# A change to a kernel

A Trainium2 kernel in raw Bass. Each change is traced through the code before it is run; then its result is given, and at the end why.

## The inputs

From the reference program:

~~~python
D_MODEL = 1024
BATCH = 1
SEQ = 1024
DEPTH = 1
POOL_WINDOWS = (2, 4, 8, 16)
POOL_GROUPS = len(POOL_WINDOWS)
POOL_WIDTH = D_MODEL
POOL_GROUP_DIM = POOL_WIDTH // POOL_GROUPS
SSM_EXPAND = 2
SSM_INNER = SSM_EXPAND * D_MODEL
SSM_HEAD_DIM = 64
SSM_HEADS = SSM_INNER // SSM_HEAD_DIM
SSM_GROUPS = 8
SSM_HEADS_PER_GROUP = SSM_HEADS // SSM_GROUPS
SSM_STATE = 128
SSM_CONV = 4
SSM_CHUNK = 128
SSM_CONV_DIM = SSM_INNER + 2 * SSM_GROUPS * SSM_STATE
SSM_NORM_GROUP = SSM_INNER // SSM_GROUPS
N_BRANCHES = 2
SPLITS = (
    POOL_WIDTH,
    POOL_WIDTH + SSM_INNER,
    POOL_WIDTH + SSM_INNER + SSM_CONV_DIM,
    POOL_WIDTH + SSM_INNER + SSM_CONV_DIM + SSM_HEADS,
    POOL_WIDTH + SSM_INNER + SSM_CONV_DIM + SSM_HEADS + D_MODEL,
)
IN_COLS = POOL_WIDTH + SSM_INNER + SSM_CONV_DIM + SSM_HEADS + N_BRANCHES * D_MODEL
PEER_HEADS = 8
PEER_KEYS = 128
PEER_EXPERTS = PEER_KEYS * PEER_KEYS
PEER_QUERY = 256
PEER_HALF = PEER_QUERY // 2
PEER_TOPK = 16
def setup_inputs(seed: int = 0) -> dict:
    key = jax.random.key(seed)
    ks = jax.random.split(key, 20)
    f32 = jnp.float32
    nrm = lambda k, shape, scale: jax.random.normal(k, shape, f32) * scale
    dt0 = jnp.exp(jax.random.uniform(ks[6], (DEPTH, SSM_HEADS), f32)
                  * (math.log(0.1) - math.log(0.001)) + math.log(0.001))
    return {
        "x": nrm(ks[0], (BATCH, SEQ, D_MODEL), 1.0),
        "w_in": nrm(ks[1], (DEPTH, D_MODEL, IN_COLS), D_MODEL ** -0.5),
        "pool_w": nrm(ks[2], (DEPTH, POOL_GROUPS, POOL_GROUP_DIM, POOL_GROUP_DIM), POOL_GROUP_DIM ** -0.5),
        "pool_scale": 1.0 + nrm(ks[3], (DEPTH, POOL_WIDTH), 0.02),
        "conv_w": nrm(ks[4], (DEPTH, SSM_CONV, SSM_CONV_DIM), SSM_CONV ** -0.5),
        "conv_b": nrm(ks[5], (DEPTH, SSM_CONV_DIM), 0.02),
        "dt_bias": dt0 + jnp.log(-jnp.expm1(-dt0)),
        "a_log": jnp.log(jax.random.uniform(ks[7], (DEPTH, SSM_HEADS), f32, 1.0, 16.0)),
        "d_skip": 1.0 + nrm(ks[8], (DEPTH, SSM_HEADS), 0.02),
        "ssm_norm_w": 1.0 + nrm(ks[9], (DEPTH, SSM_INNER), 0.02),
        "ssm_out": nrm(ks[10], (DEPTH, SSM_INNER, D_MODEL), SSM_INNER ** -0.5),
        "w_out": nrm(ks[11], (DEPTH, D_MODEL, D_MODEL), D_MODEL ** -0.5 * DN_BETA),
        "ln1_g": 1.0 + nrm(ks[12], (DEPTH, D_MODEL), 0.02),
        "ln1_b": nrm(ks[13], (DEPTH, D_MODEL), 0.02),
        "w_q": nrm(ks[14], (DEPTH, D_MODEL, PEER_HEADS * PEER_QUERY), D_MODEL ** -0.5),
        "sub_keys": nrm(ks[15], (DEPTH, 2, PEER_KEYS, PEER_HALF), PEER_HALF ** -0.5),
        "expert_u": nrm(ks[16], (DEPTH, PEER_EXPERTS, D_MODEL), D_MODEL ** -0.5),
        "expert_v": nrm(ks[17], (DEPTH, PEER_EXPERTS, D_MODEL), DN_BETA),
        "ln2_g": 1.0 + nrm(ks[18], (DEPTH, D_MODEL), 0.02),
        "ln2_b": nrm(ks[19], (DEPTH, D_MODEL), 0.02),
    }
def setup_inputs(seed=0):
    import zlib
    import numpy as np
    out = dict(_drawn_inputs(seed))
    spreads = {}
    factors = {'pool_scale': 3.237, 'd_skip': 3.517, 'ssm_norm_w': 2.791, 'ln2_g': 2.907, 'ln2_b': 2.842}
    for name, (base, spread) in spreads.items():
        noise = np.random.default_rng([zlib.crc32(name.encode()), seed]).standard_normal(out[name].shape)
        drawn = base * np.exp(spread * noise) if base else spread * noise
        out[name] = __import__('jax').numpy.asarray(drawn.astype(out[name].dtype))
    for name, factor in factors.items():
        out[name] = (out[name] * factor).astype(out[name].dtype)
    return out
~~~

## The kernel

This version passes the check below. Parts that the changes do not touch are left out, as marked.

~~~python
from contextlib import ExitStack
import concourse.bass as bass
from concourse import mybir
ALU = mybir.AluOpType
ACT = mybir.ActivationFunctionType
AX = mybir.AxisListType
F32 = mybir.dt.float32
I32 = mybir.dt.int32
U32 = mybir.dt.uint32
BF16 = mybir.dt.bfloat16
ds = bass.ds
P = 128
SEQ = 1024
D = 1024
KD = D // P
T = 256
NT = T // P
CHUNK = (1, 1, 2, 2, 2)
NC = len(CHUNK)
TILES = SEQ // P
FIRST = [sum(CHUNK[:c]) for c in range(NC + 1)]
WINDOWS = (2, 4, 8, 16)
HALO = 16
INNER = 2 * D
HEADS = 32
HD = 64
GROUPS = 8
HG = HEADS // GROUPS
GW = HG * HD
TAPS = 4
PH = 8
KEYS = 128
TOPK = 16
UNITS = NT * PH
CANDIDATES = ((1, 0, 0, 8), (1, 1, 0, 4), (0, 0, 2, 6), (0, 1, 2, 2),
              (1, 0, 8, 8), (1, 1, 4, 4), (0, 0, 8, 8), (0, 1, 4, 4), (1, 2, 2, 3), (0, 2, 3, 2), (1, 3, 3, 1))
FIRST_CAND = sum(n for _, _, _, n in CANDIDATES[:4])
NCAND = sum(n for _, _, _, n in CANDIDATES)
EXPERTS = KEYS * KEYS
ALPHA = 2.0 ** 0.25
EPS = 1e-5
NEG = -1e30
LOWEST = -3.4028234663852886e38
RING = 4
AJ = 4
BA, BC, BW, BD = 8 * AJ, 12, 4, 8
BLOCKS = BA + BC + BW + BD
MA, MC, MW, MD = 12, 8, 4, 8
TA, TW, TD = 12, 4, 8
ROWS = 12
DIAGS = 8
HALF = P // 2
LEAD = 28
PAIRED = 800
GROUP = 4
LEAD2 = 7
WIDE = 10
AHEAD = 5
TILE = PH * TOPK
PAIRS = TILES * TILE
WIDTHS = ((128, 28, 16, 42, 24), (40, 6, 6, 12, 12), (88, 16, 10, 34, 32), (124, 26, 16, 40, 38), (128, 28, 16, 42, 42))
EARLY = 24
BEGIN = [EARLY + sum(map(sum, WIDTHS[1:c])) - (0 if c else sum(WIDTHS[0])) for c in range(NC)]
END = EARLY + sum(map(sum, WIDTHS[1:]))
PA, PC, PW, PD = 32, 7, 16, 42
ATC = AJ * PA
ATW = ATC + 4 * PC
ATD = ATW + PW
EDGES = (0, ATC, ATW, ATD, ATD + PD, ATD + 2 * PD)
def step(c, off):
    stage = max(n for n in range(5) if EDGES[n] <= max(off, 0))
    length = EDGES[stage + 1] - EDGES[stage]
    return BEGIN[c] + sum(WIDTHS[c][:stage]) + (off - EDGES[stage]) * WIDTHS[c][stage] // length
def position(p):
    c = max(c for c in range(NC) if BEGIN[c] <= p)
    at = p - BEGIN[c]
    for stage, width in enumerate(WIDTHS[c]):
        if at < width:
            return c, EDGES[stage] + at * (EDGES[stage + 1] - EDGES[stage]) // width
        at -= width
def step_of_v(q):
    if q >= PAIRED:
        return q + LEAD2
    return min(q + LEAD, PAIRED)
DECAYS = (7, 8, 10, 11)
CONV = (0, 1, 3, 4)
FILL = 3
def made_main(c, m):
    if CHUNK[c] == NT:
        return True
    if m < AJ * MA:
        return m % MA not in DECAYS[2:]
    return not AJ * MA + MC + 2 <= m < AJ * MA + MC + 4
def made_turn(c, m):
    if m < AJ * TA:
        return not (c < FILL and m % TA in CONV or CHUNK[c] < NT and m % TA in (6, 9))
    return CHUNK[c] == NT or not AJ * TA + 2 <= m < AJ * TA + 4
def ordinals(made, n):
    table, total = [], 0
    for c in range(NC):
        table.append([])
        for m in range(n):
            table[c].append(total)
            total += made(c, m)
    return table + [[total]]
MAIN_AT = ordinals(made_main, AJ * MA + MC + MW + MD)
TURN_AT = ordinals(made_turn, AJ * TA + TW + TD)
def where(q):
    tile = q // TILE
    c = max(c for c in range(NC) if FIRST[c] <= tile)
    return c, tile - FIRST[c], q // TOPK - FIRST[c] * PH
def share_of_pe(p):
    if p >= END:
        return 0.6
    c, off = position(p)
    if off < ATC:
        return SHARES[c][0] if off % PA >= 19 else 0.0
    if off < ATW:
        return 0.0
    if off < ATD:
        return SHARES[c][1]
    return SHARES[c][2] if off < ATD + 30 else SHARES[c][3]
SHARES = ((0.0, 0.0, 0.0, 0.0), (0.3, 0.7, 1.0, 1.0), (0.3, 0.7, 1.0, 1.0), (0.8, 0.8, 1.0, 1.0), (0.8, 0.8, 1.0, 1.0))
# ... lines 124 to 149 left out
SETTLE = 6
# ... lines 151 to 154 left out
        end = BEGIN[c + 1] if c + 1 < NC else PAIRED
# ... lines 156 to 163 left out
BANKED = spans_of_bank()
ON_PE, ORDER, BOTH = assign_rows()
PLACE = {(table, q): n for n, (table, q, _, _) in enumerate(ORDER)}
SCAN_ROWS, ZY_ROWS = 3, 2
GUESTS = SCAN_ROWS + ZY_ROWS
ENTER, LEAVE = 8, 4
def step_of(n):
    table, q, _, _ = ORDER[n]
    return step_of_v(q) if table else q
def guest_span(c, g):
    begin = step(c, ATW if g < SCAN_ROWS else ATD) + ENTER
    return max(begin, 0), BEGIN[c + 1] - LEAVE if c + 1 < NC else PAIRED + 1
def assign_buffers():
    used, place_of, before, entry = {}, [], [], {}
    for n in range(len(ORDER)):
        p = step_of(n)
        free = list(range(ROWS))
# ... lines 181 to 193 left out
BUFFER_OF, BEFORE, ENTRY, USED = assign_buffers()
def guests_done(c, by_pe, first, last):
    spans = [range(*guest_span(c, g)) for g in range(GUESTS)]
    return max([ORDER[n][3] for g in range(first, last) for n in USED[ROWS + g]
                if step_of(n) in spans[g] and ORDER[n][2] == by_pe], default=0)
PE_ORDER = [q for q in range(PAIRS) if ON_PE[q]]
PE_NUMBER = {q: n for n, q in enumerate(PE_ORDER)}
def build(nc, x, xt, wblocks, wdt, poolw, pscale, convw, convb, dtb, alog, dskip, normw,
          ln1g, ln1b, ln2g, ln2b, subkt, eu, ev, euv, out):
    with ExitStack() as ctx:
        def sb(name, shape, dt=F32):
            return ctx.enter_context(nc.sbuf_tensor(name, shape, dt))
        def pb(name):
            return ctx.enter_context(nc.psum_tensor(name, [P, 512], F32))
        def sem(name):
            return ctx.enter_context(nc.semaphore(name))
        main = pb("main0"), pb("main1")
        turn = pb("turn0"), pb("turn1")
        hbank = ctx.enter_context(nc.psum_tensor("hbank", [P, D], F32))
        ybank, stbank = hbank[:, 0:512], hbank[:, 512:1024]
# ... lines 214 to 228 left out
        ident, upper, ones = sb("ident", [P, P]), sb("upper", [P, P]), sb("ones", [P, P])
# ... lines 230 to 245 left out
        BT, CT = sb("BT", [P, 2, T]), sb("CT", [P, 2, T])
# ... lines 247 to 252 left out
        merged = sb("merged", [P, KD, T])
        state = sb("state", [P, INNER])
        lexp = sb("lexp", [P, 2, HG, P])
        gps, asb = (lexp[:, b, :, :].rearrange("p h l -> p (h l)").rearrange("p (a t) -> p a t", a=2) for b in range(2))
        pooled = asb
        mm = sb("mm", [P, 2, HG, P])
        praw = mm[:, :, :, :].rearrange("p b h l -> p (b h l)")[:, 0:2 * (HALO + T)].rearrange("p (a t) -> p a t", a=2)
        scr = sb("scr", [P, 4 * (HALO + T)])
        psa, psb = (scr[:, a * 2 * (HALO + T):(a + 1) * 2 * (HALO + T)].rearrange("p (a t) -> p a t", a=2) for a in range(2))
        xd, xdd = (scr[:, a * 2 * GW:(a + 1) * 2 * GW].rearrange("p (b n) -> p b n", b=2) for a in range(2))
        yt1, yt2 = sb("yt1", [P, GW]), sb("yt2", [P, GW])
        NTH = NT * HEADS
        dtv, dte, dtu, dtl = (yt2[:, a * NTH:(a + 1) * NTH] for a in range(4))
        dt_ = sb("dt_", [P, NTH])
        adt = sb("adt", [P, NTH])
        adtc = sb("adtc", [P, NT, 2 * HG])
        nacum, eacum, dst, cdec = (sb(n, [P, NTH]) for n in ("nacum", "eacum", "dst", "cdec"))
        rms = sb("rms", [P, 4])
        rmsr = sb("rmsr", [P, 4])
        late = sb("late", [P, INNER // P * T])
        yT = late[:, :].rearrange("p (k t) -> p k t", k=INNER // P)
        qT = late[:, 0:1024].rearrange("p (b s t) -> p b s t", b=2, s=2)
        ssb = late[:, 1024:2048].rearrange("p (b r n) -> p b r n", b=2, r=4)
        picked = late[:, 2048:2048 + TOPK * NCAND]
        snext = late[:, 3608:3608 + 2 * KEYS].rearrange("p (s n) -> p s n", s=2)
# ... lines 278 to 306 left out
        BOTHS = len(both)
# ... lines 308 to 321 left out
        main_free = sem("main_free")
        w_made = sem("w_made")
        turn_ready = sem("turn_ready")
        turn_free = sem("turn_free")
        conv_raw = sem("conv_raw")
        conv_first, conv_sum, conv_out = sem("conv_first"), sem("conv_sum"), sem("conv_out")
        pool_raw, pool_done = sem("pool_raw"), sem("pool_done")
        dt_proj, dt_abs, dt_exp, dt_u, dt_ln = (sem(n) for n in ("dt_proj", "dt_abs", "dt_exp", "dt_u", "dt_ln"))
        adt_ready, acum_ready, dec_in, dec_ready = (sem(n) for n in ("adt_ready", "acum_ready", "dec_in", "dec_ready"))
        adtc_ready = sem("adtc_ready")
        l_ready = sem("l_ready")
        m_done = sem("m_done")
        h_banked = sem("h_banked")
        y_ready, y_free, st_ready, st_used = sem("y_ready"), sem("y_free"), sem("st_ready"), sem("st_used")
        ddiag_ready, gated = sem("ddiag_ready"), sem("gated")
        rms_sqrt, rms_rstd = sem("rms_sqrt"), sem("rms_rstd")
        yn_ready = sem("yn_ready")
        pair_merged = sem("pair_merged")
        ln1_var, ln1_std, h_ready = sem("ln1_var"), sem("ln1_std"), sem("h_ready")
# ... lines 341 to 350 left out
        BANKS = 2
        TURNED = 10
        STATE = 1
        NCONST = 10
        def spread(ap, n):
            s = list(ap.shape)
            return ap.unsqueeze(len(s)).to_broadcast(s + [n])
        def heads(table, t, j, gg):
            return table[:, ds(t * HEADS + j * 2 * HG + gg * HG, HG)]
        def weave(slots, front, per_slot=1, after=0, rest=True):
            for n, _ in enumerate(slots):
                if n >= after:
                    for _ in range(per_slot):
                        next(front, None)
            if rest:
                for _ in front:
                    pass
        def mains(c, m):
            return MAIN_AT[c + m // len(MAIN_AT[0])][m % len(MAIN_AT[0])]
        def turns(c, m):
            return TURN_AT[c + m // len(TURN_AT[0])][m % len(TURN_AT[0])]
        def scans(c, j, s):
            return 2 * AJ * FIRST[c] + 2 * CHUNK[c] * j + s
        def emptied(eng, c, m):
            eng.wait_ge(main_free, mains(c, m) + BANKS)
        def unturned(eng, c, m):
            eng.wait_ge(turn_free, turns(c, m) + BANKS)
        def conv_tile(n):
            return (xs[:, 0:2, :], xs[:, 2:4, :], BT, CT)[n]
        def place(c, x):
            return lambda off: step(c, x + off)
        def row(table, q):
            if q >= PAIRED:
                n = q - PAIRED
                return both[n % BOTHS][:, table * D:(table + 1) * D], both_ready[n % BOTHS], (n // BOTHS + 1) * 16
            r, turns_ = BUFFER_OF[PLACE[table, q]]
            return rows[r], row_ready[r], (turns_ + 1) * 16
        def number(table, q):
            if q >= PAIRED:
                return BOTH[q - PAIRED][2]
            return ORDER[PLACE[table, q]][3]
        def groups_before(q):
            return q // TOPK if q < PAIRED else PAIRED // TOPK + (q - PAIRED) // GROUP
        def rows_of_pe(q):
            return sum(ON_PE[:q])
        block = ctx.enter_context(nc.Block())
        @block.sync
        def _(sp):
            def load_blocks(c, b):
                for r in range(RING):
                    sp.wait_ge(block_done, c * BLOCKS + b + r + 1)
                    sp.dma_start(ring[r][:, :, :], wblocks[ds(b + r, 1), :, :].rearrange("o p (k n) -> (o p) k n", k=KD)
                                 ).then_inc(w_ready[r], 16)
                    if c == 0 and b == 0 and r == 1:
                        load_constants()
            def load_constants():
                for dst_, src in ((wdt_s[:, :, :], wdt), (dtb_s[:, :], dtb.to_broadcast([P, HEADS])),
                                  (a_s[:, :], alog.to_broadcast([P, HEADS])), (cw[:, :, :], convw),
                                  (cbias[:, :], convb), (psc[:, :], pscale), (nw[:, :], normw),
                                  (dsk[:, :], dskip), (subk[:, :, :], subkt),
                                  (lng2[:, :], ln2g.to_broadcast([P, D]))):
                    sp.dma_start(dst_, src).then_inc(const_dma, 16)
            def load_xt(c):
                sp.dma_start(xT[:, :, 0:CHUNK[c] * P], xt[:, :, ds(FIRST[c] * P, CHUNK[c] * P)]).then_inc(xt_ready, 16)
            def superchunk(c):
                for j in range(AJ):
# ... lines 417 to 426 left out
                sp.wait_ge(turn_ready, turns(c, AJ * TA) + TURNED)
                sp.dma_start(xres[:, 0:CHUNK[c], :], x[ds(FIRST[c] * P, CHUNK[c] * P), :].rearrange("(t p) d -> p t d", p=P)).then_inc(xres_ready, 16)
                sp.dma_start(lng1, ln1g.to_broadcast([P, D])).then_inc(xres_ready, 16)
                sp.dma_start(lnb1, ln1b.to_broadcast([P, D])).then_inc(xres_ready, 16)
                for m in range(2):
                    load_blocks(c, BA + 8 + m * 4)
                sp.wait_ge(block_done, c * BLOCKS + BA + BC + RING)
            def rest(c):
                for m in range(2):
                    load_blocks(c, BA + 16 + m * 4)
# ... lines 437 to 444 left out
        def _(pool):
            pool.memset(ones[:, :], 1.0).then_inc(const_made, 1)
            pool.memset(mask[:, :], 0.0).then_inc(const_made, 1)
            pool.wait_ge(const_dma, 16 * NCONST)
            pool.memset(ident[:, :], 0.0).then_inc(const_made, 1)
            pool.wait_ge(const_made, 3)
            pool.affine_select(out=ident[:, :], in_=ident[:, :], compare_op=ALU.not_equal, fill=1.0, base=0,
# ... lines 452 to 456 left out
            pool.iota(iota[:, :], pattern=[[EXPERTS, NCAND]], base=0, channel_multiplier=0,
                      allow_small_or_imprecise_dtypes=True).then_inc(const_made, 1)
            for w in range(4):
                pool.iota(pfix[:, w, :], pattern=[[1, 16]], base=1, channel_multiplier=0,
                          allow_small_or_imprecise_dtypes=True).then_inc(const_made, 1)
            for n, (table, q, _, _) in enumerate(ORDER):
                (c, _, u), k = where(q), q % TOPK
# ... lines 464 to 478 left out
            for n, (q, _, _) in enumerate(BOTH):
                (c, _, u), k = where(q), q % TOPK
                r = n % BOTHS
                if n == 0:
                    pool.wait_ge(block_done, NC * BLOCKS + RING)
                    pool.wait_ge(idx_ready, NC * 2)
                if n == RING + 4:
                    pool.wait_ge(row_free, guests_done(NC - 1, False, SCAN_ROWS, GUESTS))
                    pool.wait_ge(row_free_pe, guests_done(NC - 1, True, SCAN_ROWS, GUESTS))
                if n == WIDE:
                    pool.wait_ge(row_free, sum(not by_pe for _, _, by_pe, _ in ORDER))
# ... lines 490 to 497 left out
        def _(pe):
            def block_in(c, turns, n):
                pe.wait_ge(w_ready[n % RING], (c * (BLOCKS // RING) + turns + n // RING + 1) * 16)
                return ring[n % RING]
            def bank(c, m, n):
                pe.wait_ge(main_free, mains(c, m + n) + 1)
                return main[mains(c, m + n) % BANKS]
            def turn_bank(c, m, n):
                pe.wait_ge(turn_free, turns(c, m + n) + 1)
                return turn[turns(c, m + n) % BANKS]
            def channels(c, dst_, w, src):
                tc = CHUNK[c] * P
                for ct in range(2):
                    for k in range(KD):
                        last = pe.matmul(dst_[:, ct * tc:(ct + 1) * tc], w[:, k, ct * P:(ct + 1) * P], src[:, k, 0:tc],
                                         start=(k == 0), stop=(k == KD - 1))
                return last
            def tokens(c, dst_, w, src):
                for t in range(CHUNK[c]):
                    for k in range(KD):
                        last = pe.matmul(dst_[:, t * 256:(t + 1) * 256], src[:, k, t * P:(t + 1) * P], w[:, k, :],
                                         start=(k == 0), stop=(k == KD - 1))
                return last
            def dt_product(c):
                pe.wait_ge(xt_ready, (c + 1) * 16)
                pe.wait_ge(st_used, scans(c, 0, 0) + STATE)
                for t in range(CHUNK[c]):
                    for k in range(KD):
                        last = pe.matmul(stbank[:, 256 + t * HEADS:256 + (t + 1) * HEADS], xT[:, k, t * P:(t + 1) * P],
                                         wdt_s[:, k, :], start=(k == 0), stop=(k == KD - 1))
                last.then_inc(dt_proj, 1)
            def dt_sums(c):
                pe.wait_ge(adt_ready, c + 1)
                nth = CHUNK[c] * HEADS
                pe.matmul(stbank[:, 320:320 + nth], upper[:, :], adt[:, 0:nth], start=True, stop=True)
                pe.matmul(stbank[:, 384:384 + nth], ones[:, :], adt[:, 0:nth], start=True, stop=True).then_inc(acum_ready, 1)
            def scan_scores(c, j, s):
                t, gg = s // 2, s % 2
                lbank = bank(c, j * MA, DECAYS[s])
                pe.matmul(lbank[:, :], ident_short[:, :], mask4, start=True, stop=False,
                          skip_group_check=True)
                for h in range(HG):
                    last = pe.matmul(lbank[:, h * P:(h + 1) * P],
                                     adtc[:, t, gg * HG + h:gg * HG + h + 1].to_broadcast([P, P]), upper[:, :],
                                     start=False, stop=(h == HG - 1), skip_group_check=True)
                last.then_inc(l_ready, 1)
            def scan_outputs(c, j, s):
                t, gg = s // 2, s % 2
                n = scans(c, j, s)
                pe.wait_ge(m_done, n + 3)
                pe.wait_ge(y_free, n + 1)
                if s >= 2:
                    pe.wait_ge(st_used, n - 1 + STATE)
                if s == 0:
                    pe.wait_ge(ddiag_ready, c * AJ + j + 1)
                pe.matmul(ybank[:, GW:2 * GW], CT[:, gg, t * P:(t + 1) * P],
                          state[:, ds(j * 2 * GW + gg * GW, GW)], start=True, stop=False, skip_group_check=True)
                for ct in range(2):
                    pe.matmul(ybank[:, ct * P:(ct + 1) * P], xs[:, 2 * gg + ct, t * P:(t + 1) * P],
                              ddiag[:, 2 * gg + ct, :], start=False, stop=False, skip_group_check=True)
                for h in range(HG):
                    last = pe.matmul(ybank[:, h * HD:(h + 1) * HD], mm[:, s % 2, h, :],
                                     xd[:, s % 2, h * HD:(h + 1) * HD], start=False, stop=(h == HG - 1),
                                     skip_group_check=True)
                last.then_inc(y_ready, 1)
                pe.wait_ge(st_used, n + STATE)
                pe.matmul(stbank[:, 0:GW], btok[:, t, gg * P:(gg + 1) * P], xdd[:, s % 2, :],
                          start=True, stop=True).then_inc(st_ready, 1)
            def convolve(c, j, n):
                pe.wait_ge(conv_raw, (c - FILL) * 4 * AJ + j * 4 + n + 1)
                dst_ = turn_bank(c, j * TA, CONV[n])
                tc = CHUNK[c] * P
                for ct in range(2):
                    for k in range(TAPS):
                        last = pe.matmul(dst_[:, ct * tc:(ct + 1) * tc], cdiag[:, ct, k, :], craw[:, n % 2, ct, k:k + tc],
                                         start=(k == 0), stop=(k == TAPS - 1))
                last.then_inc(turn_ready, 1)
# ... lines 575 to 591 left out
            def until(p):
                nonlocal at
                while at < PAIRS and step_of_v(at) < p:
                    if ON_PE[at]:
                        sum_row(at)
                    at += 1
# ... lines 598 to 616 left out
            def front_a2(c, j):
# ... lines 618 to 634 left out
                for t in range(nt):
                    for ct in range(2):
                        last = pe.transpose(dst_[:, t * 256 + ct * P:t * 256 + (ct + 1) * P],
                                            BT[:, ct, t * P:(t + 1) * P], ident[:, :])
                last.then_inc(turn_ready, 1)
                for t in range(nt):
                    dst_ = turn_bank(c, j * TA, 8 + t)
                    for gg in range(2):
                        last = pe.matmul(dst_[:, gg * P:(gg + 1) * P], BT[:, gg, t * P:(t + 1) * P],
                                         CT[:, gg, t * P:(t + 1) * P], start=True, stop=True)
                    last.then_inc(turn_ready, 1)
                pe.wait_ge(adtc_ready, c * AJ + j + 1)
                unturned(pe, c, j * TA + 8)
                scan_scores(c, j, 0)
                for s in range(2 * nt):
                    if s < 2 * nt - 1:
                        scan_scores(c, j, s + 1)
                    until(o((22, 25, 28, 30)[s]))
                    if c and j == 0 and s == 0:
                        pe.wait_ge(row_free, number(0, BEGIN[c] - 1))
                    scan_outputs(c, j, s)
# ... lines 656 to 658 left out
            def front_a3(c, j):
                until(step(c, (j + 1) * PA + 3))
                pe.wait_ge(yn_ready, c * AJ + j + 1)
                for gg in range(2):
                    dst_ = turn_bank(c, j * TA, 10 + gg)
                    for ct in range(2):
                        for t in range(CHUNK[c]):
                            last = pe.transpose(dst_[:, (ct * CHUNK[c] + t) * P:(ct * CHUNK[c] + t + 1) * P],
                                                yg[:, t, gg * GW + ct * P:gg * GW + (ct + 1) * P], ident[:, :])
                    last.then_inc(turn_ready, 1)
# ... lines 669 to 716 left out
                def query(i, hh):
                    w = block_in(c, (BA + BC + BW) // RING + i, hh)
                    dst_ = bank(c, AJ * MA + MC + MW + i * 4, hh)
                    channels(c, dst_, w, hT).then_inc(block_done, 1)
                def score(i, hh):
                    emptied(pe, c, AJ * MA + MC + MW + i * 4 + hh + 1)
                    dst_ = turn_bank(c, AJ * TA + TW + i * 4, hh)
                    for t in range(CHUNK[c]):
                        for side in range(2):
                            n = t * 2 + side
                            last = pe.matmul(dst_[:, n * KEYS:(n + 1) * KEYS], qT[:, hh % 2, side, t * P:(t + 1) * P],
                                             subk[:, side, :], start=True, stop=True)
                    last.then_inc(turn_ready, 1)
# ... lines 730 to 794 left out
        def _(act):
            def filled(c, blocks, m):
                act.wait_ge(block_done, c * BLOCKS + blocks + RING)
                return main[mains(c, m) % BANKS]
            def turned(c, m, n):
                act.wait_ge(turn_ready, turns(c, m + n) + 1 + TURNED)
                return turn[turns(c, m + n) % BANKS]
# ... lines 802 to 816 left out
            def conv_weights(c, j, n):
                if c < FILL:
                    return
                for ct in range(2):
                    for k in range(TAPS):
                        last = act.activation(cdiag[:, ct, k, :], ident[:, :], ACT.Copy,
                                              scale=cw[:, ds(j * 8 + n * 2 + ct, 1), k:k + 1].rearrange("p a b -> p (a b)"))
                last.then_inc(conv_raw, 1)
            def raw_conv(c, j, n):
# ... lines 826 to 837 left out
                if c < FILL:
                    last.then_inc(conv_first, 1)
            def front_dt(c, part):
                nth = CHUNK[c] * HEADS
                if part == 0:
                    act.wait_ge(dt_abs, c + 1)
                    act.activation(dte[:, 0:nth], dte[:, 0:nth], ACT.Exp).then_inc(dt_exp, 1)
                elif part == 1:
                    act.wait_ge(dt_u, c + 1)
                    act.activation(dtl[:, 0:nth], dtu[:, 0:nth], ACT.Ln).then_inc(dt_ln, 1)
                else:
                    act.wait_ge(dec_in, c + 1)
                    act.activation(dst[:, 0:nth], dst[:, 0:nth], ACT.Exp)
                    act.activation(eacum[:, 0:nth], stbank[:, 320:320 + nth], ACT.Exp)
                    act.activation(cdec[:, 0:nth], stbank[:, 384:384 + nth], ACT.Exp).then_inc(dec_ready, 1)
            at = 0
            def bank_h(n):
                c, first, p, _ = BANKED[n]
                of, t, _ = where(p)
                act.wait_ge(h_ready, p // TILE + 1)
                if first:
                    act.wait_ge(y_free, 2 * AJ * (FIRST[c] + CHUNK[c]) + 1)
                    act.wait_ge(st_used, 2 * AJ * (FIRST[c] + CHUNK[c]) + STATE)
                    act.drain()
                else:
                    act.wait_ge(row_free, number(0, BANKED[n - 1][3] - 1))
                for half in range(2):
                    last = act.copy(hbank[:, half * 512:(half + 1) * 512], hb[of % 2][:, t, half * 512:(half + 1) * 512])
                last.then_inc(h_banked, 1)
            def gelu(q, n):
                b, k = q // TOPK % 2, q % TOPK
                if q >= PAIRED:
                    act.wait_ge(dot_done, q + n - PAIRED)
                else:
                    act.wait_ge(row_free, number(0, q + n - 1))
                act.activation(hgel[:, b, k:k + n], hdot[:, b, k:k + n], ACT.Gelu).then_inc(gelu_ready, 1)
            def diagonal(q):
                n, g = PE_NUMBER[q], q // TOPK
                act.wait_ge(hact_ready, groups_before(q) + 1)
                if n >= DIAGS:
                    act.wait_ge(row_free_pe, n - DIAGS + 1)
                act.activation(vdiag[:, n % DIAGS, :], spots[:, :], ACT.Copy,
                               scale=hact[:, g % 2, q % TOPK:q % TOPK + 1]).then_inc(vdiag_ready, 1)
            def tile_std(t):
                act.wait_ge(ln2_var, t + 1)
                act.activation(pstd[:, :], pstd[:, :], ACT.Sqrt).then_inc(ln2_std, 1)
            def tile_out(t):
                act.wait_ge(out_ready, t + 1)
                act.dma_start(out[ds(t * P, P), :], acc[t % 2][:, :]).then_inc(out_done, 16)
            def until(p):
                nonlocal at
# ... lines 889 to 914 left out
            def front_a1(c, j):
# ... lines 916 to 920 left out
                if c and j == 0:
                    act.wait_ge(row_free, guests_done(c - 1, False, 0, GUESTS))
                    if guests_done(c - 1, True, 0, GUESTS):
                        act.wait_ge(row_free_pe, guests_done(c - 1, True, 0, GUESTS))
                act.copy(praw[:, :, HALO:HALO + tc], src).then_inc(main_free, 1)
                act.copy(praw[:, :, 0:HALO], tail)
# ... lines 927 to 929 left out
                src = filled(c, j * 8 + 2, j * MA + 1)[:, 0:2 * tc].rearrange("p (a t) -> p a t", a=2)
                act.activation(gps[:, :, 0:tc], src, ACT.Sigmoid).then_inc(main_free, 1)
                if j:
                    until(o(5))
# ... lines 934 to 946 left out
            def silu_z(c, j, g):
                nt = CHUNK[c]
                src = filled(c, j * 8 + 7 + g, j * MA + 6 + 3 * g)[:, 0:nt * GW].rearrange("p (t n) -> p t n", t=nt)
                act.activation(zs[:, 0:nt, g * GW:(g + 1) * GW], src, ACT.Silu).then_inc(main_free, 1)
            def front_a2(c, j):
                o = place(c, j * PA)
# ... lines 953 to 972 left out
                for t in range(nt):
                    act.copy(xtok[:, t, :], turned(c, j * TA, 5 + t)[:, :]).then_inc(turn_free, 1)
                act.copy(btok[:, 0:nt, :], turned(c, j * TA, 7)[:, 0:nt * 256].rearrange("p (t n) -> p t n", t=nt)
                         ).then_inc(turn_free, 1)
                until(o(20))
                for t in range(nt):
                    act.copy(cbs[:, 2 * t:2 * t + 2, :],
                             turned(c, j * TA, 8 + t)[:, 0:2 * P].rearrange("p (g l) -> p g l", g=2)).then_inc(turn_free, 1)
            def decays(c, j, s):
                n = scans(c, j, s)
                act.wait_ge(l_ready, n + 1)
                act.wait_ge(m_done, n + 1)
                t, gg = s // 2, s % 2
                lbank = main[mains(c, j * MA + DECAYS[s]) % BANKS]
                for h in range(HG):
                    last = act.activation(lexp[:, s % 2, h, :], lbank[:, h * P:(h + 1) * P], ACT.Exp,
                                          bias=nacum[:, ds(t * HEADS + j * 2 * HG + gg * HG + h, 1)])
                last.then_inc(main_free, 1)
            def front_a3(c, j):
                o = place(c, j * PA)
                steps = 2 * CHUNK[c]
                for s in range(steps):
# ... lines 995 to 999 left out
                for s in range(steps):
                    act.wait_ge(gated, scans(c, j, s) + 1)
                    act.activation(yT[:, j * 4 + s, 0:GW], yg[:, s // 2, (s % 2) * GW:(s % 2 + 1) * GW], ACT.Square,
                                   accum_out=rms[:, s:s + 1])
# ... lines 1004 to 1011 left out
            def turned_y(c, j):
                tc = CHUNK[c] * P
                for gg in range(2):
                    src = turned(c, j * TA, 10 + gg)
                    for ct in range(2):
                        k = j * 4 + gg * 2 + ct
                        last = act.activation(yT[:, ds(k, 1), 0:tc], src[:, ct * tc:(ct + 1) * tc].unsqueeze(1), ACT.Copy,
                                              scale=nw[:, ds(k, 1)])
                    last.then_inc(turn_free, 1)
# ... lines 1021 to 1051 left out
            def front_d(c):
                def query(i, hh):
                    tc = CHUNK[c] * P
                    src = filled(c, BA + BC + BW + i * 4 + hh + 1, AJ * MA + MC + MW + i * 4 + hh
                                 )[:, 0:2 * tc].rearrange("p (a t) -> p a t", a=2)
                    act.copy(qT[:, hh % 2, :, 0:tc], src).then_inc(main_free, 1)
                def score(i, hh):
                    n = 2 * CHUNK[c]
                    src = turned(c, AJ * TA + TW + i * 4, hh)[:, 0:n * KEYS].rearrange("p (a n) -> p a n", a=n)
                    act.wait_ge(topk_done, c * PH + i * 4 + hh + 1)
                    act.copy(ssb[:, hh % 2, 0:n, :], src).then_inc(turn_free, 1)
                def exps(i):
                    act.wait_ge(sm_in, c * 2 + i + 1)
                    all_ = bex[:, 0:4 * CHUNK[c], :]
                    act.activation(all_, all_, ACT.Exp).then_inc(sm_exp, 1)
# ... lines 1067 to 1110 left out
                exps(1)
            act.dma_start(lnb2[:, :], ln2b.to_broadcast([P, D])).then_inc(out_done, 16)
            act.sem_inc(main_free, BANKS)
            act.sem_inc(turn_free, BANKS)
# ... lines 1115 to 1129 left out
        def _(dve):
            def front_dt(c):
# ... lines 1132 to 1143 left out
                dve.wait_ge(dt_exp, c + 1)
                dve.tensor_scalar(u, e, 1.0, None, ALU.add).then_inc(dt_u, 1)
                dve.drain()
                dve.tensor_scalar(dt, u, -1.0, None, ALU.add)
# ... lines 1148 to 1156 left out
                dve.drain()
                dve.scalar_tensor_tensor(out=dt, in0=v, scalar=0.0, in1=l, op0=ALU.max, op1=ALU.add)
                dve.drain()
                dve.tensor_tensor(ad.rearrange("p (t h) -> p t h", t=nt), dt.rearrange("p (t h) -> p t h", t=nt),
                                  a_s[:, :].unsqueeze(1).to_broadcast([P, nt, HEADS]), ALU.mult).then_inc(adt_ready, 1)
                yield
                dve.wait_ge(acum_ready, c + 1)
                dve.tensor_scalar(na, stbank[:, 320:320 + nth], -1.0, None, ALU.mult)
                dve.drain()
                dve.tensor_tensor(de, stbank[:, 384:384 + nth], na, ALU.add).then_inc(dec_in, 1)
                yield
                dve.wait_ge(dec_ready, c + 1)
                dve.tensor_tensor(de, de, dt, ALU.mult)
                dve.drain()
            def pooling(c, j, first):
                dve.wait_ge(pool_raw, c * AJ + j + 1)
                if c and j == 0 and guests_done(c - 1, True, 0, GUESTS):
                    dve.wait_ge(row_free_pe, guests_done(c - 1, True, 0, GUESTS))
                tc = CHUNK[c] * P
                E = HALO + tc
                src, dst_, reach = praw, psa, 1
# ... lines 1178 to 1198 left out
            def convolution(c, j, n):
# ... lines 1200 to 1202 left out
                for k in range(TAPS - 1):
                    for ct in range(2):
                        w = cw[:, ds(j * 8 + n * 2 + ct, 1), k:k + 1].rearrange("p a b -> p (a b)")
                        last = dve.scalar_tensor_tensor(out=dst_[:, ct, :], in0=craw[:, n % 2, ct, k:k + tc], scalar=w,
                                                        in1=dst_[:, ct, :], op0=ALU.mult, op1=ALU.add)
                    if k < TAPS - 2:
                        dve.drain()
                last.then_inc(conv_sum, 1)
                yield
            def merge_pool(c, j):
                unturned(dve, c, j * TA + 3)
                tc = CHUNK[c] * P
                dve.tensor_tensor(merged[:, ds(j * 2, 2), 0:tc], asb[:, :, 0:tc], gps[:, :, 0:tc], ALU.mult)
                for t in range(CHUNK[c]):
                    last = dve.tensor_copy(adtc[:, t, :], adt[:, ds(t * HEADS + j * 2 * HG, 2 * HG)])
                last.then_inc(adtc_ready, 1)
                yield
            def scan_pre(c, j, s):
                t, gg = s // 2, s % 2
                n = scans(c, j, s)
                xv = xtok[:, t, gg * GW:(gg + 1) * GW].rearrange("p (h d) -> p h d", h=HG)
                dve.tensor_tensor(xd[:, s % 2, :].rearrange("p (h d) -> p h d", h=HG), xv,
                                  spread(heads(dt_, t, j, gg), HD), ALU.mult)
                dve.tensor_tensor(xdd[:, s % 2, :].rearrange("p (h d) -> p h d", h=HG), xv,
                                  spread(heads(dst, t, j, gg), HD), ALU.mult)
                yield
                emptied(dve, c, j * MA + DECAYS[s] + 1)
                dve.tensor_tensor(mm[:, s % 2, :, :], lexp[:, s % 2, :, :],
                                  cbs[:, s, :].unsqueeze(1).to_broadcast([P, HG, P]), ALU.mult).then_inc(m_done, 1)
                yield
            def scan_post(c, j, s):
# ... lines 1234 to 1243 left out
                dve.drain()
                dve.tensor_tensor(yt1[:, :], yt1[:, :], ybank[:, 0:GW], ALU.add).then_inc(y_free, 1)
                dve.wait_ge(st_ready, n + 1)
                dve.tensor_tensor(st, st, stbank[:, 0:GW], ALU.add).then_inc(st_used, 1)
                yield
                dve.drain()
                y = yg[:, t, gg * GW:(gg + 1) * GW]
                if s == 1:
                    emptied(dve, c, j * MA + 10)
                dve.tensor_tensor(y, yt1[:, :], zs[:, t, gg * GW:(gg + 1) * GW], ALU.mult).then_inc(gated, 1)
                yield
            def rms_scale(c, j):
                steps = 2 * CHUNK[c]
                yield
                dve.wait_ge(rms_sqrt, c * AJ + j + 1)
                dve.reciprocal(rmsr[:, 0:steps], rms[:, 0:steps]).then_inc(rms_rstd, 1)
                yield
            def scan(c, j):
                unturned(dve, c, j * TA + 8)
                yield from scan_pre(c, j, 0)
                steps = 2 * CHUNK[c]
                for s in range(steps):
                    if s < steps - 1:
                        yield from scan_pre(c, j, s + 1)
                    yield from scan_post(c, j, s)
                yield from rms_scale(c, j)
            def front_pair(c, q):
                tc = CHUNK[c] * P
                g, m = (a[:, q % 2, :, :].rearrange("p a b -> p (a b)")[:, 0:2 * tc].rearrange("p (a t) -> p a t", a=2)
                        for a in (lexp, mm))
                dst_ = merged[:, 2 * q:2 * q + 2, 0:tc]
                emptied(dve, c, AJ * MA + 2 * q + 2)
                dve.tensor_tensor(m, m, g, ALU.mult)
                dve.drain()
                dve.tensor_tensor(dst_, dst_, m, ALU.add).then_inc(pair_merged, 1)
                yield
            def front_w(c):
                for t in range(CHUNK[c]):
# ... lines 1282 to 1292 left out
                    dve.drain()
                    dve.tensor_scalar(lstd[:, t:t + 1], mv[:, t, 1:2], EPS, None, ALU.add).then_inc(ln1_var, 1)
                    yield
                    dve.wait_ge(ln1_std, FIRST[c] + t + 1)
# ... lines 1297 to 1328 left out
            def candidates(c):
# ... lines 1330 to 1363 left out
                dve.tensor_tensor(bex[:, 0:n_u, :], bm[:, 0:n_u, :], bm[:, 0:n_u, 0:1].to_broadcast([P, n_u, TOPK]),
                                  ALU.subtract).then_inc(sm_in, 1)
                dve.drain()
                yield
            def pick(u, units, k, n):
                shape = [P, units, 8, n]
                apart = picked[:, 0:units * 8 * n]
                at_ = posf[:, u:u + units, k:k + 8].unsqueeze(3).to_broadcast(shape)
                expert = candi[:, u:u + units, 0:n].unsqueeze(2).to_broadcast(shape)
                dve.tensor_tensor(apart.bitcast(I32).rearrange("p (u k n) -> p u k n", u=units, k=8), expert, at_, ALU.subtract)
                dve.drain()
                dve.tensor_reduce(self_[:, u:u + units, k:k + 8],
                                  apart.bitcast(U32).rearrange("p (u k n) -> p u k n", u=units, k=8), AX.X, ALU.min)
                dve.drain()
# ... lines 1378 to 1400 left out
            def front_d(c, i):
                for hh in range(4):
                    yield from side_topk(c, i, hh)
                yield from candidates(c)
                yield from choose(c, i)
# ... lines 1406 to 1418 left out
            def weights(q, n):
                g, k = divmod(q, TOPK)
                b = g % 2
                c, _, u = where(q)
                dve.wait_ge(gelu_ready, groups_before(q) + 1)
                dve.tensor_tensor(hact[:, b:b + 1, k:k + n], hgel[:, b:b + 1, k:k + n],
                                  gate[c % 2][:, ds(u, 1), k:k + n], ALU.mult).then_inc(hact_ready, 1)
            summed = weighed = 0
            def sum_row(q):
# ... lines 1428 to 1437 left out
                dve.scalar_tensor_tensor(out=a, in0=r, scalar=hact[:, g % 2, k:k + 1],
                                         in1=a, op0=ALU.mult, op1=ALU.add).then_inc(row_free, 1)
                summed = number(1, q)
            def start_tile(t):
                c, at, _ = where(t * TILE)
                h = hb[c % 2][:, at, :]
                dve.wait_ge(out_done, max(t, 1) * 16)
                dve.tensor_scalar(acc[t % 2][:, :], h, ALPHA, None, ALU.mult)
                dve.drain()
            def finish_tile(t):
# ... lines 1448 to 1461 left out
                dve.drain()
                dve.tensor_scalar(pstd[:, :], pmv[:, 1:2], EPS, None, ALU.add).then_inc(ln2_var, 1)
                yield
                yield
# ... lines 1466 to 1500 left out
            def until(p):
                nonlocal at
                for o in range(at, p):
                    pair(o)
                at = max(at, p)
            def weave(p, front, steps):
                nonlocal at
                start, done = at, 0
                for o in range(start, p):
                    pair(o)
                    while done * (p - start) < (o + 1 - start) * steps:
                        next(front, None)
                        done += 1
                at = max(at, p)
                for _ in front:
                    pass
# ... lines 1517 to 1519 left out
            dve.sem_inc(topk_done, 2)
            dve.memset(eps[:, :], EPS)
            dve.memset(ctail[:, :, :], 0.0)
            dve.memset(ptail[:, :, :], 0.0)
            dve.memset(state[:, :], 0.0)
            dve.drain()
            dve.wait_ge(const_made, 11)
            dve.tensor_copy(ident_short[:, :], ident[:, :])
            dve.tensor_tensor(spots[:, :], ident[:, 0:HALF], ident[:, HALF:P], ALU.add)
            dve.tensor_copy(mask_short[:, :], mask[:, :])
            for w in range(4):
                dve.tensor_scalar(pfix[:, w, :], pfix[:, w, :], float(WINDOWS[w]), None, ALU.min)
            dve.drain()
            dve.reciprocal(pfix[:, :, :], pfix[:, :, :])
            dve.drain()
            for w in range(4):
                dve.tensor_scalar(pfix[:, w, :], pfix[:, w, :], float(WINDOWS[w]), None, ALU.mult)
            dve.wait_ge(const_dma, 16 * NCONST)
            dve.wait_ge(a_made, 1)
# ... lines 1539 to 1576 left out
_OUT = (1, SEQ, D)
def kernel(**inputs):
# ... lines 1579 to 1585 left out
    def blk(w, col):
        return w[:, col:col + 256].reshape(KD, P, 256).transpose(1, 0, 2).reshape(P, KD * 256)
# ... lines 1588 to 1592 left out
    so = a["ssm_out"][0]
# ... lines 1594 to 1597 left out
    def by_block(v):
        v = v.reshape(-1, 4096)
        cols = []
        for j in range(AJ):
            for c0 in (512 * j, 512 * j + 256, INNER + 256 * j, INNER + D + 256 * j):
                cols += [v[:, c0:c0 + P], v[:, c0 + P:c0 + 2 * P]]
        return np.stack(cols, 0).transpose(2, 0, 1)
# ... lines 1605 to 1624 left out
    args = [nc.dram_tensor(k, v.shape, mybir.dt.from_np(v.dtype), kind="ExternalInput").ap() for k, v in arrays.items()]
    args.append(nc.dram_tensor("h_out", (SEQ, D), F32, kind="ExternalOutput").ap())
# ... lines 1627 to 1630 left out
~~~

## The check

Each version is built for the chip and then run in the instruction-level simulator with its race detector on. The run must end, and the outputs must be finite and agree with the reference within bounds. A version can fail by a data race, a semaphore race, a deadlock, NaN or inf, wrong values, a read of memory that it has not written, or a refusal by the build. The simulator fills memory that was never written with NaN and refuses most reads of bytes that still belong to an earlier tile. The race detector takes semaphore waits and drains, with what follows from them, as order. Queue order serves between TensorE's matmuls and transposes, except in the row-tile case below; on another engine it does not order a compute instruction's write after an earlier compute instruction's read, whatever the distance. It also counts as data races, when nothing orders them, two engines on one PSUM bank and 32-partition quadrant, reads included; two matmuls from different row tiles of one tiling mode into one bank and quadrant; and two Pool instructions in which different Q7 cores both read or both write the same 16 partitions, the cores being counted from each operand's start partition. A wait on an engine's compute instruction covers its earlier compute instructions. Most reads of SBUF or PSUM bytes last written under another tensor's name are refused, padding included.

## Change 1, to the kernel above

~~~diff
--- before.py
+++ after.py
@@ -262,10 +262,11 @@
         xd, xdd = (scr[:, a * 2 * GW:(a + 1) * 2 * GW].rearrange("p (b n) -> p b n", b=2) for a in range(2))
         yt1, yt2 = sb("yt1", [P, GW]), sb("yt2", [P, GW])
         NTH = NT * HEADS
+        CUT = 3 * HEADS
         dtv, dte, dtu, dtl = (yt2[:, a * NTH:(a + 1) * NTH] for a in range(4))
         dt_ = sb("dt_", [P, NTH])
         adt = sb("adt", [P, NTH])
-        adtc = sb("adtc", [P, NT, 2 * HG])
+        cuts, which = sb("cuts", [P, NT, P], BF16), sb("which", [P, HEADS], BF16)
         nacum, eacum, dst, cdec = (sb(n, [P, NTH]) for n in ("nacum", "eacum", "dst", "cdec"))
         rms = sb("rms", [P, 4])
         rmsr = sb("rmsr", [P, 4])
@@ -328,7 +329,7 @@
         pool_raw, pool_done = sem("pool_raw"), sem("pool_done")
         dt_proj, dt_abs, dt_exp, dt_u, dt_ln = (sem(n) for n in ("dt_proj", "dt_abs", "dt_exp", "dt_u", "dt_ln"))
         adt_ready, acum_ready, dec_in, dec_ready = (sem(n) for n in ("adt_ready", "acum_ready", "dec_in", "dec_ready"))
-        adtc_ready = sem("adtc_ready")
+        cuts_ready = sem("cuts_ready")
         l_ready = sem("l_ready")
         m_done = sem("m_done")
         h_banked = sem("h_banked")
@@ -530,16 +531,22 @@
                 pe.wait_ge(adt_ready, c + 1)
                 nth = CHUNK[c] * HEADS
                 pe.matmul(stbank[:, 320:320 + nth], upper[:, :], adt[:, 0:nth], start=True, stop=True)
-                pe.matmul(stbank[:, 384:384 + nth], ones[:, :], adt[:, 0:nth], start=True, stop=True).then_inc(acum_ready, 1)
+                pe.matmul(stbank[:, 384:384 + nth], ones[:, :], adt[:, 0:nth], start=True, stop=True)
+                pe.wait_ge(y_free, scans(c, 0, 0) + 1)
+                for t in range(CHUNK[c]):
+                    last = pe.matmul(ybank[0:CUT, t * P:(t + 1) * P],
+                                     adt[:, t * HEADS:(t + 1) * HEADS].unsqueeze(1).to_broadcast([P, 3, HEADS]),
+                                     upper[:, :], start=True, stop=True)
+                last.then_inc(acum_ready, 1)
             def scan_scores(c, j, s):
                 t, gg = s // 2, s % 2
                 lbank = bank(c, j * MA, DECAYS[s])
                 pe.matmul(lbank[:, :], ident_short[:, :], mask4, start=True, stop=False,
                           skip_group_check=True)
                 for h in range(HG):
-                    last = pe.matmul(lbank[:, h * P:(h + 1) * P],
-                                     adtc[:, t, gg * HG + h:gg * HG + h + 1].to_broadcast([P, P]), upper[:, :],
-                                     start=False, stop=(h == HG - 1), skip_group_check=True)
+                    head = j * 2 * HG + gg * HG + h
+                    last = pe.matmul(lbank[:, h * P:(h + 1) * P], which[0:CUT, head:head + 1].to_broadcast([CUT, P]),
+                                     cuts[0:CUT, t, :], start=False, stop=(h == HG - 1), skip_group_check=True)
                 last.then_inc(l_ready, 1)
             def scan_outputs(c, j, s):
                 t, gg = s // 2, s % 2
@@ -643,7 +650,7 @@
                         last = pe.matmul(dst_[:, gg * P:(gg + 1) * P], BT[:, gg, t * P:(t + 1) * P],
                                          CT[:, gg, t * P:(t + 1) * P], start=True, stop=True)
                     last.then_inc(turn_ready, 1)
-                pe.wait_ge(adtc_ready, c * AJ + j + 1)
+                pe.wait_ge(cuts_ready, c + 1)
                 unturned(pe, c, j * TA + 8)
                 scan_scores(c, j, 0)
                 for s in range(2 * nt):
@@ -858,6 +865,8 @@
                 if first:
                     act.wait_ge(y_free, 2 * AJ * (FIRST[c] + CHUNK[c]) + 1)
                     act.wait_ge(st_used, 2 * AJ * (FIRST[c] + CHUNK[c]) + STATE)
+                    if c + 1 < NC:
+                        act.wait_ge(cuts_ready, c + 2)
                     act.drain()
                 else:
                     act.wait_ge(row_free, number(0, BANKED[n - 1][3] - 1))
@@ -1165,6 +1174,19 @@
                 dve.drain()
                 dve.tensor_tensor(de, stbank[:, 384:384 + nth], na, ALU.add).then_inc(dec_in, 1)
                 yield
+                sums, rest = ybank[:, 0:nt * P], yt1[:, 0:nt * P]
+                cut = cuts[:, 0:nt, :].rearrange("p t l -> p (t l)")
+                mid, low = slice(HEADS, 2 * HEADS), slice(2 * HEADS, CUT)
+                dve.tensor_copy(cut[0:CUT, :], sums[0:CUT, :])
+                dve.drain()
+                dve.tensor_tensor(rest[0:CUT, :], sums[0:CUT, :], cut[0:CUT, :], ALU.subtract)
+                dve.drain()
+                dve.tensor_copy(cut[mid, :], rest[mid, :])
+                dve.tensor_copy(cut[low, :], rest[low, :])
+                dve.drain()
+                dve.tensor_tensor(rest[low, :], rest[low, :], cut[low, :], ALU.subtract)
+                dve.drain()
+                dve.tensor_copy(cut[low, :], rest[low, :]).then_inc(cuts_ready, 1)
                 dve.wait_ge(dec_ready, c + 1)
                 dve.tensor_tensor(de, de, dt, ALU.mult)
                 dve.drain()
@@ -1213,9 +1235,6 @@
                 unturned(dve, c, j * TA + 3)
                 tc = CHUNK[c] * P
                 dve.tensor_tensor(merged[:, ds(j * 2, 2), 0:tc], asb[:, :, 0:tc], gps[:, :, 0:tc], ALU.mult)
-                for t in range(CHUNK[c]):
-                    last = dve.tensor_copy(adtc[:, t, :], adt[:, ds(t * HEADS + j * 2 * HG, 2 * HG)])
-                last.then_inc(adtc_ready, 1)
                 yield
             def scan_pre(c, j, s):
                 t, gg = s // 2, s % 2
@@ -1526,6 +1545,9 @@
             dve.wait_ge(const_made, 11)
             dve.tensor_copy(ident_short[:, :], ident[:, :])
             dve.tensor_tensor(spots[:, :], ident[:, 0:HALF], ident[:, HALF:P], ALU.add)
+            dve.tensor_tensor(yt1[:, 0:HEADS], ident[:, 0:HEADS], ident[:, HEADS:2 * HEADS], ALU.add)
+            dve.drain()
+            dve.tensor_tensor(which[:, :], yt1[:, 0:HEADS], ident[:, 2 * HEADS:CUT], ALU.add)
             dve.tensor_copy(mask_short[:, :], mask[:, :])
             for w in range(4):
                 dve.tensor_scalar(pfix[:, w, :], pfix[:, w, :], float(WINDOWS[w]), None, ALU.min)
~~~

### Trace

1. The hunks, in order.
   - Buffers: `CUT` = 96. `adtc` [P,2,8] F32 goes. `cuts` [P,2,128] BF16 and `which` [P,32] BF16 arrive.
   - Semaphores: `adtc_ready` becomes `cuts_ready`.
   - `dt_sums`: a new wait on `y_free`, and one or two matmuls into `ybank[0:96]`. `acum_ready` moves to the last of them.
   - `scan_scores`: the four head matmuls read `which` and `cuts` with K = 96.
   - PE `front_a2`: the per-`j` wait `adtc_ready >= c*AJ+j+1` becomes `cuts_ready >= c+1`.
   - `bank_h`: a new ACT wait `cuts_ready >= c+2`.
   - DVE `front_dt`: builds `cuts` through `yt1`.
   - `merge_pool`: loses the `adtc` copies and their increment.
   - Setup: `which` is built from `ident` through `yt1`.

2. Space. Per partition, `cuts` takes 512 B and `which` 64 B; `adtc` gives back 64 B. Growth is about 512 B, and the total cannot be formed from the printed lines.

3. Does the arithmetic hold? Row p of the new product is head p mod 32, and column l is the sum of `adt` over tokens up to l. `cut` rows 0-31 get bf16(S). Rows 32-63 get bf16(S - high). Rows 64-95 get that rounded, subtracted again and rounded. `which[p, head]` is 1 where p mod 32 equals head for p < 96. The K = 96 product is therefore high + mid + low, about 24 bits of S. The old product `adtc` broadcast against `upper` gave the same S in every row. Values agree.

4. Operands. The stationary [P,3,32] is 96 columns and the output is 96 partitions by 128 or 256 columns, one bank. The DVE slices start at partitions 0, 32 and 64 with input and output in the same quadrant, and only one input is in PSUM. An odd `head` in `which` starts 2 bytes past a word, which the Trainium skill's SBUF page allows for bf16 (element alignment). K = 96 starts at partition 0, as the mask matmul does, so no second row position appears. Legal.

5. `has_written` in `ybank`. The new matmuls use `start=True`, and nothing accumulates after them. `scan_outputs` begins with `start=True` on 128 partitions, which clears all four quadrants of the bank. Later `start=False` matmuls overwrite columns 0-255, then add. Clean.

6. `ybank` between users. For c = 1, `scans(1,0,0)` = 8, so PE waits `y_free >= 9`, the value that marks scan 7's read of `ybank` as finished; for c = 0 it waits for 1, as the first `scan_outputs` does. DVE then reads the bank after `acum_ready`. The next PE write, in `scan_outputs(c,0,0)`, comes after PE has waited `cuts_ready >= c+1`. ACT's `bank_h` write for c waits `cuts_ready >= c+2`, so the DVE reads for c+1 come first. Ordered both ways.

7. Can that ACT wait close a cycle? If DVE met a pair needing `h_banked` before the fifth segment of `front_dt(c+1)`, it would hang. The call sites lie in left-out lines, so this stays open without evidence against the kernel.

8. Same-engine hazards in the new DVE block. Copy, drain, subtract, drain, two copies to disjoint rows, drain, in-place subtract, drain, copy. Each read after write and write after read has a drain between. The closing `dve.drain()` of the segment separates the last read of `yt1` from the next `scan_post`. Earlier `yt1` reads precede several `front_dt` drains. In setup, `yt1` is drained before `which` reads it, and `which` reaches PE through `cuts_ready`. `adt` is rewritten only after `acum_ready`, which now follows the added reads.

9. `cuts` rewritten for c+1 while PE still reads c? The DVE write follows `acum_ready >= c+2`; PE issued that after the `y_free` wait for all scans of c, and completion covers the earlier `scan_scores`. Closed.

10. The removed lines carried more than `adtc`. In `merge_pool`, DVE executes `dve.tensor_tensor(merged[...], asb[...], gps[...], ALU.mult)`, then the copies, then `.then_inc(adtc_ready, 1)`. `gps` is `lexp` half 0 and `asb` is `lexp` half 1. PE's wait `adtc_ready >= c*AJ+j+1` stood before `scan_scores(c, j, 0)`, whose `l_ready` releases ACT's `decays`. `decays` writes `lexp[:, s % 2, h, :]`. So the old chain was: DVE reads `lexp`, `adtc_ready`, PE, `l_ready`, ACT writes `lexp`.

11. Does another line order that read before the write? Take c = 0, j = 1, s = 0, so n = 2.
    - `cuts_ready >= 1` was already met at j = 0, and says nothing of `merge_pool(0, 1)`.
    - `m_done >= 3` in `decays`: `scan_outputs` for n waits n+3, so two units precede the first scan. The value 3 therefore needs only scan 0, from j = 0.
    - `unturned(pe, c, j*TA+8)` counts `turn_free`, raised by ACT's copies in the printed lines.
    - `main_free` for the score bank counts evacuations, not the merge.
    - `ddiag_ready` is waited in `scan_outputs`, after `scan_scores` 0 and 1 have been issued.

12. Could convolution close it? For c < 3, DVE raises `conv_sum`. A wait on a convolution issued after the merge would cover the merge read. The order of those generator calls is left out. For c = 3 and 4, `convolve` runs on PE and ACT scales `cdiag`, so DVE raises no such signal. There, ACT's `row_free` or `hact_ready` waits inside `until` could cover the merge, and their places are partly left out. A middle trip such as c = 3, j = 1 has no printed closing line.

13. The write for s = 1 is the same case: `scan_scores(c,j,1)` is issued before `scan_outputs(c,j,0)`, so `asb` in half 1 is exposed too. `merged` itself is read much later.

14. Weighing. The numbers, the legality and the `ybank` handover hold. The possible cycle in step 7 has no printed support. The lost DVE-to-PE-to-ACT order on `lexp` is the one place where the printed lines had an order and now show none: `merge_pool` reads `gps` and `asb`, and `decays` overwrites them. Incidental waits in left-out lines may still cover it. The forecast is a data race on `lexp`, with real uncertainty.

Verdict before the run: it fails with a data race (chance of passing: 42 in 100).

### Result

The version was refused by the build.

~~~text
AssertionError: matmul: the stationary operand (lhsT) lowers to [[64, 128], [0, 3], [1, 32]], which must be a [K, M] pattern with exactly one free dimension (got 3 dims including the partition dim); slice or rearrange lhsT so its free dims merge (the compiler back end: "RHS AP can only have one free dimension")
  line 1649, in kernel: build(nc, *args)
  line 498, in build: @block.tensor
  line 791, in _: dt_sums(0)
  line 537, in dt_sums: last = pe.matmul(ybank[0:CUT, t * P:(t + 1) * P],
~~~

## Trying a fix

The message, raised at line 537 inside `dt_sums(0)`, rejects the stationary operand of the new `ybank[0:CUT, ...]` matmul. Its pattern `[[64, 128], [0, 3], [1, 32]]` is 128 partitions of the 64-column `adt`, then three repeats with step 0, then 32 heads. A step of 0 cannot merge with a step of 1, so two free dimensions remain where one is allowed. The change's `.unsqueeze(1).to_broadcast([P, 3, HEADS])` sets this off, and step 4 called it legal. The repair can supply 96 real columns per tile. `yt1` has 256 columns, enough for 2 x 96 = 192, and DVE reuses it only after `acum_ready`, so no new buffer is needed. Three 32-column matmuls would also do, but would introduce column positions. The `which` broadcast has a single free dimension and stays.

~~~diff
--- before.py
+++ after.py
@@ -536,5 +536,5 @@
                 for t in range(CHUNK[c]):
                     last = pe.matmul(ybank[0:CUT, t * P:(t + 1) * P],
-                                     adt[:, t * HEADS:(t + 1) * HEADS].unsqueeze(1).to_broadcast([P, 3, HEADS]),
+                                     yt1[:, t * CUT:(t + 1) * CUT],
                                      upper[:, :], start=True, stop=True)
                 last.then_inc(acum_ready, 1)
@@ -1168,5 +1168,10 @@
                 dve.drain()
                 dve.tensor_tensor(ad.rearrange("p (t h) -> p t h", t=nt), dt.rearrange("p (t h) -> p t h", t=nt),
-                                  a_s[:, :].unsqueeze(1).to_broadcast([P, nt, HEADS]), ALU.mult).then_inc(adt_ready, 1)
+                                  a_s[:, :].unsqueeze(1).to_broadcast([P, nt, HEADS]), ALU.mult)
+                dve.drain()
+                for t in range(nt):
+                    last = dve.tensor_copy(yt1[:, t * CUT:(t + 1) * CUT].rearrange("p (r h) -> p r h", r=3),
+                                           adt[:, t * HEADS:(t + 1) * HEADS].unsqueeze(1).to_broadcast([P, 3, HEADS]))
+                last.then_inc(adt_ready, 1)
                 yield
                 dve.wait_ge(acum_ready, c + 1)
~~~

The stationary operand becomes 96 adjacent columns with one free dimension. `adt_ready` now follows the copies, and a drain separates them from the write of `adt`. DVE overwrites `yt1` only after `acum_ready`, which follows the matmuls that read it. No space or semaphore is added. The refusal hid everything after the build, so the lost order on `lexp` from steps 10 to 13 may now show as a data race. That is the main risk. Chance of passing: 45 in 100.

The patched version failed with a data race.

~~~text
RaceCondition: Single-core race (core 0)
WRITE(lexp) without proper synchronization with prior op READ(lexp) which is DVE instruction #69, but this WRITE is only synchronized with DVE instructions through #68.
Prior Instruction I-23452 : DVE TensorTensor wait:S[turn_free]>=3 out=[dt.float32@merged_set:[[2048, 128], [256, 2], [1, 128]]] in=[dt.float32@lexp_set+512:[[1024, 128], [256, 2], [1, 128]], dt.float32@lexp_set:[[1024, 128], [256, 2], [1, 128]]] op=AluOpType.mult 
Current Instruction I-18802 : ACT Activation wait:S[m_done]>=1 out=[dt.float32@lexp_set:[[1024, 128], [1, 128]]] in=[dt.float32@main1_set:[[512, 128], [1, 128]], dt.float32@nacum_set:[[64, 128], [1, 1]], 1, 0] func=ActivationFunctionType.Exp 
~~~

### A second try, on top of the first

The first try's cause held: the build now passes, and the fault forecast in steps 10 to 14 shows. The message's DVE instruction #69 is the multiply of `merge_pool`, which waits `turn_free >= 3` and reads `lexp` at offset 512 (`asb`) and 0 (`gps`). The ACT Exp of `decays(0, 0, 0)`, with `m_done >= 1` and output at offset 0, is ordered only through #68. `cuts_ready >= 1` is raised in `front_dt`, ahead of this multiply. The removed `adtc_ready` increment came after the multiply, and PE waited for it before `scan_scores`, whose `l_ready` releases `decays`. The repair must count merges once per `j`. `cuts_ready`, raised once per `c`, cannot do so; a separate semaphore on the multiply, waited for at the old PE place, restores the chain for both halves.

~~~diff
--- before.py
+++ after.py
@@ -330,5 +330,5 @@
         dt_proj, dt_abs, dt_exp, dt_u, dt_ln = (sem(n) for n in ("dt_proj", "dt_abs", "dt_exp", "dt_u", "dt_ln"))
         adt_ready, acum_ready, dec_in, dec_ready = (sem(n) for n in ("adt_ready", "acum_ready", "dec_in", "dec_ready"))
-        cuts_ready = sem("cuts_ready")
+        cuts_ready, merge_read = sem("cuts_ready"), sem("merge_read")
         l_ready = sem("l_ready")
         m_done = sem("m_done")
@@ -652,4 +652,5 @@
                     last.then_inc(turn_ready, 1)
                 pe.wait_ge(cuts_ready, c + 1)
+                pe.wait_ge(merge_read, c * AJ + j + 1)
                 unturned(pe, c, j * TA + 8)
                 scan_scores(c, j, 0)
@@ -1240,5 +1241,6 @@
                 unturned(dve, c, j * TA + 3)
                 tc = CHUNK[c] * P
-                dve.tensor_tensor(merged[:, ds(j * 2, 2), 0:tc], asb[:, :, 0:tc], gps[:, :, 0:tc], ALU.mult)
+                dve.tensor_tensor(merged[:, ds(j * 2, 2), 0:tc], asb[:, :, 0:tc], gps[:, :, 0:tc], ALU.mult
+                                  ).then_inc(merge_read, 1)
                 yield
             def scan_pre(c, j, s):
~~~

The multiply raises `merge_read` once per `c` and `j`, so the count is c*AJ+j+1, as `adtc_ready` had. PE waits for it before the scores, and ACT follows through `l_ready`, so both halves of `lexp` are covered. The wait repeats the old kernel's order and adds no cycle. The risks left are the `cuts_ready` wait in `bank_h` from step 7 and any later race on `ybank` or `yt1`, since this fault showed at c = 0. Chance of passing: 72 in 100.

The patched version passed the check.

The run confirms both patches together; the patched version was not run on a chip. The `merge_read` hunk alone was never run. They cure the faults for the check and keep the `cuts` scheme. They add DVE copies and a drain before `adt_ready`. As in the kernel before the change, the score matmuls wait for the same `j`'s merge. The first try's statement that DVE overwrites `yt1` only after `acum_ready` is printed for `front_dt` itself. That no `scan_post` runs between its segments rests on call sites in left-out lines, and on the run that passed. A separate tensor could hold the repeated columns instead of `yt1`.

## Why change 1 failed

The builder's assertion gives the deciding rule: a matmul's stationary operand is a [K, M] pattern with exactly one free dimension. Before the change, the sums in `dt_sums` used `upper` and `ones` as stationary operands, which keep to it.

The second fault has its own rule: a write on one engine to bytes that another engine read earlier needs a semaphore chain that starts at or after the read. `adtc_ready` was that chain's first link until the change removed it with the copies that carried it.

On a chip. The build refuses this version, so no program exists and nothing reaches a chip.

The trace in hindsight. Step 4 read "The stationary [P,3,32] is 96 columns" and closed with "Legal". It counted elements and checked partitions and alignment, but never wrote out the step and count pairs. The count of 96 columns is right; what it took for granted is that 3 repeats of 32 form one free dimension. Step 14 repeated the error in saying that the legality holds.

The other stationary operands in the printed code show the contrast. `w[:, k, ct * P:(ct + 1) * P]`, `xT[:, k, t * P:(t + 1) * P]` and `which[0:CUT, head:head + 1].to_broadcast([CUT, P])` each have one free dimension; the last is a single step of 0.

Steps 10 to 14 named a race on `lexp` between `merge_pool` and `decays`, and the run after the first try bore it out. Step 12 left open whether a convolution's `conv_sum` could cover the read for c < 3; at the first scan of c = 0 nothing did. The cycle that step 7 left open did not show: the patched version keeps the wait in `bank_h` and ran to its end. The verdict named a fault that was there, but a build refusal is met before any race, and step 4 had ruled the refusal out.

To carry over. When a change gives a matmul a new stationary operand, for instance one built with `unsqueeze` and `to_broadcast`, write out its step and count pairs and check that the free dimensions merge into one. A repeat with step 0 around a run of several columns does not merge. When a change removes an increment, list every earlier read and write on that engine that the increment also covered, and check that each conflict it ordered is still ordered by something else.
